# A change to a kernel

A Trainium2 kernel in raw Bass. Each change is traced through the code before it is run; then its result is given, and at the end why.

## The inputs

From the reference program:

~~~python
D_MODEL = 1024
BATCH = 1
SEQ = 256
DEPTH = 2
N_A_LAYERS = DEPTH // 2
N_B_LAYERS = DEPTH - N_A_LAYERS
PLE_DIM = 256
DN_ALPHA = (2.0 * DEPTH) ** 0.25
DN_BETA = (8.0 * DEPTH) ** -0.25
NORM_EPS = 1e-5
ML_HEADS = 8
ML_QK_DIM = D_MODEL // (2 * ML_HEADS)
ML_V_DIM = D_MODEL // ML_HEADS
ML_CHUNK = 64
ML_Q_END = ML_HEADS * ML_QK_DIM
ML_K_END = 2 * ML_HEADS * ML_QK_DIM
ML_V_END = ML_K_END + ML_HEADS * ML_V_DIM
ML_I_END = ML_V_END + ML_HEADS
ML_F_END = ML_I_END + ML_HEADS
ML_IN_COLS = ML_F_END + D_MODEL
MLA_HEADS = 8
MLA_NOPE_DIM = 128
MLA_ROPE_DIM = 64
MLA_V_DIM = 128
MLA_KV_RANK = 256
MLA_Q_RANK = 384
ROPE_THETA = 10000.0
ATTN_BLOCK = 128
PEER_HEADS = 8
PEER_N_KEYS = 128
PEER_N_EXPERTS = PEER_N_KEYS * PEER_N_KEYS
PEER_KEY_DIM = 256
PEER_HALF = PEER_KEY_DIM // 2
PEER_TOPK = 16
PEER_BLOCK = 128
DEPTH_2 = 1
HEAD_DIM = 64
NSA_HEADS = 8
NSA_KV_HEADS = 2
NSA_GROUP = NSA_HEADS // NSA_KV_HEADS
CMP_BLOCK = 32
CMP_STRIDE = 16
CMP_HIDDEN = 256
def setup_inputs(seed=0):
    out = dict(first_inputs(seed))
    for name, value in second_inputs(seed + 1).items():
        if name != "x":
            out[name + "_2"] = value
    return out
def setup_inputs(seed=0):
    import zlib
    import numpy as np
    out = dict(_drawn_inputs(seed))
    spreads = {}
    factors = {'a_hn_g': 3.746,
     'kv_norm_g': 7.147,
     'b_q_norm_g': 8.0,
     'cmp_pos_k_2': 48.537,
     'cmp_b1_k_2': 200.0,
     'cmp_pos_v_2': 3.539,
     'cmp_b1_v_2': 28.634,
     'conv_b_2': 5.374,
     'conv_ln_g_2': 2.997,
     'conv_ln_b_2': 8.0,
     'gla_b_alpha_2': 8.0,
     'gla_norm_g_2': 4.3,
     'ple_norm_g_2': 25.849,
     'cmp_w1_k_2': 2.677}
    for name, (base, spread) in spreads.items():
        noise = np.random.default_rng([zlib.crc32(name.encode()), seed]).standard_normal(out[name].shape)
        drawn = base * np.exp(spread * noise) if base else spread * noise
        out[name] = jnp.asarray(drawn.astype(out[name].dtype))
    for name, factor in factors.items():
        out[name] = (out[name] * factor).astype(out[name].dtype)
    return out
~~~

## The kernel

This version passes the check below. Parts that the changes do not touch are left out, as marked.

~~~python
import math
from contextlib import ExitStack
import concourse.bass as bass
import numpy as np
from concourse import mybir
F32 = mybir.dt.float32
I32 = mybir.dt.int32
U32 = mybir.dt.uint32
ALU = mybir.AluOpType
ACT = mybir.ActivationFunctionType
AX = mybir.AxisListType
P = 128
# ... lines 13 to 28 left out
GROUP = 4
QUAD = P // GROUP
NH, NKV, HD = 8, 2, 64
CB, CS, NCMP, CHID = 32, 16, 15, 256
# ... lines 33 to 48 left out
def constants():
    r, c = np.arange(P)[:, None], np.arange(P)[None, :]
    parts = {
        "ident": (r == c) * 1.0,
# ... lines 53 to 58 left out
        "spread": (r % QUAD == c[:, 0:QUAD]) * 1.0,
# ... lines 60 to 67 left out
    at, where = 0, {}
# ... lines 69 to 72 left out
def build(nc, a, consts, cwhere, scratch, out):
    ctx = ExitStack()
    with ctx:
        named = {}
        def sb(name, shape, dt=F32, stack=ctx):
            named[name] = named.get(name, 0) + 1
            name += f"_{named[name]}" if named[name] > 1 else ""
            return stack.enter_context(nc.sbuf_tensor(name, shape, dt))
        bank = [ctx.enter_context(nc.psum_tensor(f"bank{i}", [P, 512], F32)) for i in range(BANKS)]
# ... lines 82 to 98 left out
        ident = con("ident")
# ... lines 100 to 109 left out
        def tick(name, n=1):
            S(name)
            count[name] += n
            return sems[name], n
# ... lines 114 to 117 left out
        chain = {nc.vector: "dve_step", nc.scalar: "act_step", nc.gpsimd: "pool_step"}
# ... lines 119 to 129 left out
        def result(name):
            return bank[jobs[name][0]]
# ... lines 132 to 135 left out
        def bank_free(name):
            return S(f"bank_free{jobs[name][0]}")
# ... lines 138 to 219 left out
        mm, tr = nc.tensor.matmul, nc.tensor.transpose
        def mul(out_, lhsT, rhs, start, stop):
            return mm(out_, lhsT, rhs, start=start, stop=stop, skip_group_check=True)
        BOTH = tuple(range(TT))
        def pe_turn(pe, tag, src, wait_name, nk=KD, tiles=BOTH):
            for tt in tiles:
                if wait_name:
                    pe.wait_ge(*nth(wait_name, tt + 1))
                for g in range(0, nk, 4):
# ... lines 229 to 232 left out
                    for j in range(n):
                        last = tr(b[:, j * P:(j + 1) * P], src[:, tt, (g + j) * P:(g + j + 1) * P], ident)
# ... lines 235 to 243 left out
        def copy(e, o, i, scale=None):
            if e is nc.scalar:
                return nc.scalar.activation(o, i, ACT.Copy, scale=scale or 1.0)
            if scale:
                return nc.vector.tensor_scalar(o, i, scale, None, ALU.mult)
            return nc.vector.tensor_copy(o, i)
# ... lines 250 to 258 left out
        def pe_colpair(pe, w, name, rhs, starts, m=P, t=slice(0, T)):
# ... lines 260 to 269 left out
        def pe_vector(which, name):
            pick = ident[0:VECTORS, vector_of[which]:vector_of[which] + 1].broadcast_to([VECTORS, P])
# ... lines 272 to 276 left out
        def keep_warm(n, cols=512):
            for _ in range(n):
                mul(XP[:, 0:cols], ident, CN[:, 0:cols], True, True)
        def keep_warm_in_bank(name, n):
# ... lines 281 to 283 left out
            for x in range(n):
                last = mul(b[:, :], ident, CN[:, 0:512], True, True)
# ... lines 286 to 294 left out
        A = nc.scalar
# ... lines 296 to 316 left out
        def dve_residual(tag, scale, tiles=BOTH):
            for tt in tiles:
                for cb in range(2):
                    s = slice(cb * 512, cb * 512 + 512)
# ... lines 321 to 338 left out
        def dve_token_norm(tt, key, beside=0, meanwhile=None):
# ... lines 340 to 344 left out
            for i in range(2):
                s = slice(i * 512, (i + 1) * 512)
# ... lines 347 to 349 left out
            for i in range(2):
                s = slice(i * 512, (i + 1) * 512)
# ... lines 352 to 383 left out
        PE = nc.tensor
# ... lines 385 to 400 left out
        small_at, at = {}, 0
# ... lines 402 to 422 left out
        def store_and_load(block):
            @block.sync
            def _(sp):
                at, n_id = cwhere["ident"]
# ... lines 427 to 462 left out
        def logsig_steps(tmp, name):
            A.wait_ge(*nth(name + "_abs", 1))
            A.activation(tmp, tmp, ACT.Exp, scale=-1.0).then_inc(*tick("act_step"))
            A.wait_ge(*now("act_step"))
            A.activation(tmp, tmp, ACT.Ln, bias=1.0).then_inc(*tick(name + "_ln"))
            A.wait_ge(*now(name + "_ln"))
        def pe_keys(pe, tag):
            pe.wait_ge(*landed(f"keys{tag}"))
            w = slot_of(f"keys{tag}")
            for g in range(4):
# ... lines 473 to 475 left out
                for j in range(4):
                    last = tr(b[:, j * P:(j + 1) * P], w[:, 4 * g + j, :], ident)
# ... lines 478 to 484 left out
        def mlstm(block, st, KEYT):
# ... lines 486 to 506 left out
            def _(pe):
# ... lines 508 to 523 left out
                for s in "qk":
                    pe.wait_ge(*landed(f"a_{s}"))
                    w = slot_of(f"a_{s}")
                    for i in range(2):
                        pe_colpair(PE, w, f"{s}{i}", XT, [256 * i, 256 * i + 128])
                        if (s, i) == ("q", 0):
# ... lines 530 to 533 left out
                            for x in range(2):
                                for tt in range(TT):
                                    last = tr(b[0:MH, x * T + tt * P:x * T + (tt + 1) * P], GTOK[:, tt, x * MH:(x + 1) * MH], ident)
# ... lines 537 to 572 left out
                for i in range(TT):
                    tr(b[:, i * MH:(i + 1) * MH], GM[:, i * P:(i + 1) * P], ident[0:MH, 0:MH])
                for i in range(TT):
                    last = tr(b[:, (TT + i) * MH:(TT + i + 1) * MH], NMT[:, i * P:(i + 1) * P], ident[0:MH, 0:MH])
                last.then_inc(bank_ready("gt"), 1)
                for i in range(MH + 1):
                    if i < MH:
# ... lines 580 to 586 left out
                        r = slice(64 * (h % 2), 64 * (h % 2) + 64)
# ... lines 588 to 618 left out
            def _(act):
# ... lines 620 to 633 left out
                A.activation(GTS[:, :, :], b[:, 0:2 * MH].rearrange("p (t h) -> p t h", t=TT), ACT.Copy).then_inc(*tick("act_step"))
                A.wait_ge(*now("act_step"))
# ... lines 636 to 641 left out
                for h in range(MH):
# ... lines 643 to 646 left out
                    A.activation(WT[h % 2][:, 0:T], b[:, 0:T], ACT.Exp, bias=GTS[:, 0, h:h + 1]).then_inc(*tick("act_step"))
# ... lines 648 to 841 left out
        def pe_to_quads(src, name):
# ... lines 843 to 846 left out
            for k in range(GROUP):
                for q in range(GROUP):
                    last = mul(b[QUAD * k:QUAD * k + QUAD, q:GROUP * m:GROUP], ident[:, QUAD * q:QUAD * q + QUAD],
# ... lines 850 to 859 left out
        def spread(tt, x):
            part = Y[:, tt, :] if x == 2 else later["spread"][:, min(x, 2), :]
            return part.rearrange("p (j t) -> p j t", t=QUAD)
        def dve_spread(n, half):
            tt, name = passes[n][1], f"gv{half}"
            V.wait_ge(bank_ready(name), turn(name))
            for x in (2 * half, 2 * half + 1):
                gates = result(name)[:, QUAD * (x % 2):QUAD * (x % 2) + QUAD]
                V.tensor_tensor(spread(tt, x), con("spread").unsqueeze(1).broadcast_to([P, QUAD, QUAD]),
                                gates.unsqueeze(2).broadcast_to([P, QUAD, QUAD]), ALU.mult).then_inc(spread_ready, 1)
            V.wait_ge(spread_ready, 4 * (n // 2) + 2 * half + 2)
            V.sem_inc(bank_free(name), 1)
        def pe_share(n, g0=0, g1=PICKS // GROUP):
            accs, tt = (result("accA"), result("accB")), passes[n][1]
            for g in range(g0, g1):
                first, end = g == 0, g == PICKS // GROUP - 1
                x, j = divmod(GROUP * g, QUAD)
                PE.wait_ge(spread_ready, 4 * (n // 2) + x + 1)
                weights = spread(tt, x)
                for pair in ((0, 1), (2, 3)):
                    for q in pair:
                        PE.wait_ge(*arrived(n, GROUP * g + q))
                    for q in pair:
                        to, row = slice(QUAD * q, QUAD * q + QUAD), ROWBUF[slot(n, GROUP * g + q)]
# ... lines 884 to 886 left out
                    for q in pair:
                        to, row = slice(QUAD * q, QUAD * q + QUAD), ROWBUF[slot(n, GROUP * g + q)]
# ... lines 889 to 898 left out
        def dve_sums(n):
# ... lines 900 to 909 left out
            for i, name in enumerate(("accA", "accB")):
                V.wait_ge(bank_ready(name), turn(name))
                s = slice(i * 512, (i + 1) * 512)
# ... lines 913 to 916 left out
        def weigh(block, st, n):
# ... lines 918 to 920 left out
            halves = [slice(0, PICKS // 2), slice(PICKS // 2, PICKS)]
# ... lines 922 to 1006 left out
        def peer_route(block, st, l, tiles, tag, KEYT, KEYT1):
# ... lines 1008 to 1032 left out
            def best_pairs(tt, half):
                HH = PH // 2
                NP = HH * TOPK
                hs, ks = slice(half * HH, (half + 1) * HH), slice(half * NP, (half + 1) * NP)
                tv = TV[:, :, :].rearrange("p (h c) k -> p h c k", c=2)
                for c, i0, i1, nj in ((slice(0, 64), 0, 4, TOPK), (slice(64, NCAND), 4, TOPK, 4)):
# ... lines 1039 to 1084 left out
            def queries(w, tt, e):
                pe_colpair(PE, w, f"q{e}{tt}", XT, [P * x for x in range(4)], t=slice(tt * P, (tt + 1) * P))
# ... lines 1087 to 1122 left out
            def pick_half(tt, half):
                lists = slice(8 * half, 8 * half + 8)
# ... lines 1125 to 1135 left out
            def dve_residual_half(tt, cb):
                s, name = slice(cb * 512, cb * 512 + 512), f"o{cb}{tt}"
# ... lines 1138 to 1232 left out
        def embed(block, st, src, gate_key, proj_key, which, normed=False, tiles=BOTH):
# ... lines 1234 to 1239 left out
            def _(pe):
                params_here(pe)
                pe_turn(PE, "xt", src, None, tiles=tiles)
                for tt in tiles:
# ... lines 1244 to 1246 left out
                    for j in range(2):
                        last = tr(b[:, j * P:(j + 1) * P], PIN[:, which, tt, j * P:(j + 1) * P], ident)
# ... lines 1249 to 1286 left out
            def _(dve):
# ... lines 1288 to 1296 left out
                for cb in range(2):
                    for tt in tiles:
                        s = slice(cb * 512, cb * 512 + 512)
# ... lines 1300 to 1310 left out
        def mla(block, st, tt, KNT, VM, KRT):
# ... lines 1312 to 1332 left out
            t = slice(tt * P, (tt + 1) * P)
# ... lines 1334 to 1336 left out
            def _(pe):
# ... lines 1338 to 1349 left out
                for j in range(KVR // P):
                    tr(b[:, j * P:(j + 1) * P], CK[:, j * P:(j + 1) * P], ident)
                tr(b[0:ROPE, KVR:KVR + P], KRR[:, 0, :], ident).then_inc(bank_ready("ckt"), 1)
# ... lines 1353 to 1355 left out
                for j in range(QR // P):
                    last = tr(b[:, j * P:(j + 1) * P], CQ[:, j * P:(j + 1) * P], ident)
# ... lines 1358 to 1362 left out
                one = slice(0, P)
# ... lines 1364 to 1386 left out
                for e in range(2):
# ... lines 1388 to 1391 left out
                    for j in range(4):
                        last = tr(b[0:ROPE, j * P:(j + 1) * P], QRR[:, 4 * e + j, :], ident)
# ... lines 1394 to 1396 left out
                for i in range(AH + 2):
                    if i < AH:
# ... lines 1399 to 1404 left out
                        mul(b[:, n - P:n], ident, con("mask_q"), False, True).then_inc(bank_ready(f"s{h}"), 1)
                    if 1 <= i <= AH:
# ... lines 1407 to 1411 left out
                        for j in range(tt + 1):
                            last = tr(b[:, j * P:(j + 1) * P], PR[h % 2][:, j * P:(j + 1) * P], ident)
                        last.then_inc(bank_ready(f"t{h}"), 1)
                    if i >= 2:
# ... lines 1416 to 1420 left out
                        v = slice(h * AV, (h + 1) * AV)
# ... lines 1422 to 1436 left out
            def _(act):
# ... lines 1438 to 1451 left out
                copy(A, CKT[:, :, :], b[:, 0:KVR].rearrange("p (k t) -> p k t", k=2)).then_inc(*tick("act_step"))
# ... lines 1453 to 1574 left out
        def pe_turn_halves(tt, tag, src, wait_name, k=0):
            for g in range(2):
# ... lines 1577 to 1581 left out
                for j in range(4):
                    last = tr(b[:, j * P:(j + 1) * P], src[:, tt, (4 * g + j) * P:(4 * g + j + 1) * P], ident)
# ... lines 1584 to 1592 left out
        def act_rms(key, tiles, root=True):
# ... lines 1594 to 1609 left out
        def dve_rms(key, tiles, done="h_ready"):
# ... lines 1611 to 1616 left out
            for k, tt in enumerate(tiles):
                cells, root = rms_cells(tt)
                dve_rsqrt(key, tiles[-1], cells, root, k + 1)
                for i in range(2):
                    s = slice(i * 512, (i + 1) * 512)
# ... lines 1622 to 1626 left out
        def gain_turn(e, which, tt, g):
# ... lines 1628 to 1635 left out
            for j in range(4):
                k = 4 * g + j
                ins = A.activation(XT[:, k, tt * P:(tt + 1) * P], b[:, j * P:(j + 1) * P], ACT.Copy, scale=GAINS[:, k, v:v + 1])
                if j < 3:
                    ins.then_inc(*tick("act_step"))
# ... lines 1641 to 1644 left out
                gain_turn(A, which, tt, g)
        def act_rms_early(key, which, tt):
            act_turn_early(which, tt)
            act_rms(key, (tt,))
        def dve_rms_early(key, which, tt):
            if by_pool(tt):
                gain_turn(V, which, tt, 1)
            cells, root = rms_cells(tt)
            gather_some(3)
            V.wait_ge(*nth(key + "_sq", 1))
            V.tensor_scalar(cells, cells, 1.0 / D, EPS2, ALU.mult, ALU.add).then_inc(*tick(key + "_var"))
            gather_some(1)
            V.wait_ge(*now(key + "_var"))
            dve_rsqrt(key, tt, cells, root)
            if not by_pool(tt):
                V.sem_inc(S(key + "_rstd"), 1)
                count[key + "_rstd"] += 1
        def xt_split(tt):
            return ([(tt, 0), (tt, 1)], []) if not by_pool(tt) else ([(tt, 0)], [(tt, 1)])
        def xt_splits(tiles):
            if by_pool(tiles[-1]):
                return [(tt, 0) for tt in tiles], [(tt, 1) for tt in tiles]
            return [(tt, g) for tt in tiles for g in range(2)], []
        DK, DV = GK // GH, GV // GH
        NCH = T // GCH
        N0 = 7
        def tails():
            with ExitStack() as st:
                kept = {
                    "KS": sb("KS", [P, 2, NKV, T], F32, st), "VS": sb("VS", [P, 2, TT, NKV * HD], F32, st),
                    "CT": sb("CT", [P, 2, NKV, T], F32, st), "CH": sb("CH", [P, 2, CW - 1 + T], F32, st),
                    "STB": sb("STB", [P, 3, GV], F32, st), "QBD": sb("QBD", [P, GH, P], F32, st),
                    "AM": sb("AM", [P, GH, P], F32, st), "HID": sb("HID", [P, 2, 2, NKV, NCMP], F32, st),
                    "KCMP": sb("KCMP", [P, NKV, NCMP], F32, st), "VCMP": sb("VCMP", [NCMP, NKV, HD], F32, st),
                    "CWT": sb("CWT", [P, 2, 32], F32, st), "POST": sb("POST", [P, 2, CB // 2], F32, st),
                    "BIAS": sb("BIAS", [P, NH, STRIP], F32, st),
                }
                later["bias"] = (kept["BIAS"], meetings[0])
                phase(embed, X, "ple_gate10_", "ple_proj10", 1, tiles=(0,))
                for tt in range(TT):
                    if tt == 1:
                        phase(peer_done, 7)
                        phase(embed, X, "ple_gate11_", "ple_proj11", 1, tiles=(1,), with_pool=True)
                    with ExitStack() as own:
                        QT = sb("QT2", [P, NH // 2, P], F32, own)
                        NG = sb("NG", [P, NH, 3], F32, own)
                        phase(mixers_in, tt, QT, NG, kept, with_pool=by_pool(tt))
                        phase(nsa_attention, tt, QT, NG, kept)
                    phase(mixers_out, tt)
                    if tt == 0:
                        phase(weigh, 6)
                    phase(ffn, (tt,), with_pool=by_pool(tt))
                    if tt == 1:
                        finish(block, st)
        def mixers_in(block, st, tt, QT, NG, kept):
            KS, VS, CT, CH, STB, QBD, AM, HID, KCMP, VCMP, CWT, POST, BIAS = (kept[k] for k in (
                "KS", "VS", "CT", "CH", "STB", "QBD", "AM", "HID", "KCMP", "VCMP", "CWT", "POST", "BIAS"))
            t = slice(tt * P, (tt + 1) * P)
            j0, j1 = ((0, N0), (N0, NCMP))[tt]
            nb = j1 - j0
            chunks = (2 * tt, 2 * tt + 1)
            states = [c for c in chunks if c < NCH - 1]
            FLT = sb("FLT", [P, 2, CB // 2, NKV * nb], F32, st)
            SGC = sb("SGC", [P, 2, P], F32, st)
            CACC = sb("CACC", [P, 2, P], F32, st)
            CV = sb("CV", [P, CC], F32, st)
            CV2 = sb("CV2", [P, CC], F32, st)
            GAT = sb("GAT", [GR, P], F32, st)
            LX = sb("LX", [P, GK], F32, st)
            LA = sb("LA", [P, GK], F32, st)
            E1 = sb("E1", [P, P], F32, st)
            E2 = sb("E2", [P, P], F32, st)
            E3 = sb("E3", [P, P], F32, st)
            BS = sb("BS", [P, P], F32, st)
            QG = sb("QG", [P, P], F32, st)
            KG = sb("KG", [P, P], F32, st)
            KDC = sb("KDC", [P, P], F32, st)
            KDT = sb("KDT", [P, GK], F32, st)
            GVS = sb("GVS", [P, GV], F32, st)
            GRS = sb("GRS", [P, GV], F32, st)
# ... lines 1725 to 1731 stand in the diff
                def ready(name):
                    b = job(name)
                    if turn(name) > 1:
                        PE.wait_ge(bank_free(name), turn(name) - 1)
                    return b
                pe_vector("mix", "mix")
                if tt == 1:
                    keep_warm(1)
                if tt == 0:
                    b = ready("post")
                    for k in range(2):
                        last = tr(b[:, k * 16:(k + 1) * 16], CPOS[:, k, :], ident[0:CB // 2, 0:CB // 2])
                    last.then_inc(bank_ready("post"), 1)
                    b = ready("gains")
                    for k in range(KD):
                        last = tr(b[:, k * VECTORS:(k + 1) * VECTORS], VEC[:, k * P:(k + 1) * P], ident[0:VECTORS, 0:VECTORS])
                    last.then_inc(bank_ready("gains"), 1)
                    b = ready("cwt")
                    for k in range(2):
                        last = tr(b[:, k * 32:k * 32 + CW], CONVW[:, k * P:(k + 1) * P], ident[0:CW, 0:CW])
                    last.then_inc(bank_ready("cwt"), 1)
                pe_turn_halves(tt, "xt", Y, "h_ready")
                pe_turned((tt,), "xt")
                pe.wait_ge(*landed(f"n_in{tt}0"))
                w = slot_of(f"n_in{tt}0")
                pe_colpair(PE, w, "nq", XT, [0, 128, 256, 384], t=t)
                weight_read(f"n_in{tt}0", "nq")
                pe.wait_ge(*landed(f"n_in{tt}1"))
                w = slot_of(f"n_in{tt}1")
                pe_colpair(PE, w, "ck", XT, [0, 128], t=t)
                pe_colpair(PE, w, "ks0", XT, [256], t=t)
                pe_rows(PE, w, "vs0", XT, tt, 384, 128)
                weight_read(f"n_in{tt}1", "vs0")
                pe.wait_ge(*landed(f"n_in{tt}2"))
                w = slot_of(f"n_in{tt}2")
                pe_colpair(PE, w, "ks1", XT, [0], t=t)
                pe_rows(PE, w, "vs1", XT, tt, 128, 128 + 24)
                weight_read(f"n_in{tt}2", "vs1")
                pe.wait_ge(*landed(f"n_in{tt}3"))
                w = slot_of(f"n_in{tt}3")
                pe_colpair(PE, w, "conv", XT, [0, 128, 256, 384], t=t)
                weight_read(f"n_in{tt}3", "conv")
                pe.wait_ge(*landed(f"n_in{tt}4"))
                w = slot_of(f"n_in{tt}4")
                pe_colpair(PE, w, "gqk", XT, [0, 128], t=t)
                pe_rows(PE, w, "gv", XT, tt, 256, 256)
                weight_read(f"n_in{tt}4", "gv")
                pe.wait_ge(*landed(f"n_in{tt}5"))
                w = slot_of(f"n_in{tt}5")
                pe_colpair(PE, w, "ga", XT, [0], GR, t=t)
                pe_rows(PE, w, "gr", XT, tt, GR, 256)
                weight_read(f"n_in{tt}5", "gr")
                pe.wait_ge(bank_free("ga"), turn("ga"))
                b = ready("la")
                mul(b[:, 0:GK], GAT[:, :], WAL[:, :], True, True).then_inc(bank_ready("la"), 1)
                def hidden(k):
                    pe.wait_ge(*landed(f"w1{tt}{'kv'[k]}"))
                    w = slot_of(f"w1{tt}{'kv'[k]}")
# ... lines 1790 to 1803 stand in the diff
                    keep_warm(2)
                pe.wait_ge(*nth("decay_ready", 1))
                b = ready("gb")
                mul(b[:, 0:P], LA[:, :], con("tri"), True, True).then_inc(bank_ready("gb"), 1)
                hidden_turned(0)
                pe.wait_ge(*nth("conv_ready", 1))
                b = ready("cvt")
                for c in range(2):
                    last = tr(b[:, c * P:(c + 1) * P], CACC[:, c, :], ident)
                last.then_inc(bank_ready("cvt"), 1)
                if tt == 1:
                    keep_warm(2)
                pe.wait_ge(*nth("k_decayed", 1))
                b = ready("kdt")
                tr(b[:, 0:P], KDC[:, :], ident).then_inc(bank_ready("kdt"), 1)
                if tt == 1:
                    keep_warm(1)
                pe.wait_ge(*nth("q_spread", 1))
                b = ready("at")
                mul(b[:, :], KG[:, :], QBD[:, :, :], True, True).then_inc(bank_ready("at"), 1)
                pe.wait_ge(bank_free("kdt"), turn("kdt"))
                pe.wait_ge(bank_free("gv"), turn("gv"))
                for c in states:
                    r = slice(GCH * (c % 2), GCH * (c % 2) + GCH)
                    b = ready(f"sd{c}")
                    mul(b[:, 0:GV], KDT[r, :], GVS[r, :], True, True).then_inc(bank_ready(f"sd{c}"), 1)
                hidden(1)
                pe.wait_ge(bank_free("at"), turn("at"))
                for c in states:
                    pe.wait_ge(bank_free(f"sd{c}"), turn(f"sd{c}"))
                b = ready("go")
                for h in range(GH):
                    mul(b[:, h * DV:(h + 1) * DV], AM[:, h, :], GVS[:, h * DV:(h + 1) * DV], h == 0, False)
                for c in chunks:
                    if c:
                        r = GCH * (c % 2)
                        last = mul(b[r:r + GCH, 0:GV], QG[:, r:r + GCH], STB[:, c - 1, :], False, True)
                last.then_inc(bank_ready("go"), 1)
                hidden_turned(1)
                pe.wait_ge(bank_free("hid0"), turn("hid0"))
                pe.wait_ge(bank_free("hid1"), turn("hid1"))
                b = ready("kcmp")
                for t2 in range(2):
                    last = mul(b[0:HD, 0:NKV * nb], W2[:, 0, t2, :], HID[:, 0, t2, :, j0:j1], t2 == 0, t2 == 1)
                last.then_inc(bank_ready("kcmp"), 1)
                b = ready("vcmp")
                for g in range(NKV):
                    for t2 in range(2):
                        last = mul(b[0:j1, g * HD:(g + 1) * HD], HID[:, 1, t2, g, 0:j1], W2[:, 1, t2, :], t2 == 0, t2 == 1)
                last.then_inc(bank_ready("vcmp"), 1)
                if tt == 1:
                    keep_warm(3)
            @block.scalar
            def _(act):
                act_rms("mix", (tt,))
                if tt == 0:
                    A.wait_ge(bank_ready("post"), turn("post"))
                    b = result("post")
                    copy(A, POST[:, :, :], b[:, 0:32].rearrange("p (k j) -> p k j", k=2)).then_inc(bank_free("post"), 1)
                    A.wait_ge(bank_ready("gains"), turn("gains"))
                    v = vector_of["ffn"]
                    copy(A, GAINS[:, :, :], result("gains")[:, 0:KD * VECTORS].rearrange("p (k v) -> p k v", k=KD)[:, :, v:v + 2]).then_inc(bank_free("gains"), 1)
                    A.wait_ge(bank_free("gains"), turn("gains"))
                    A.wait_ge(bank_ready("cwt"), turn("cwt"))
                    b = result("cwt")
                    copy(A, CWT[:, :, 0:CW], b[:, 0:64].rearrange("p (k j) -> p k j", k=2)[:, :, 0:CW]).then_inc(bank_free("cwt"), 1)
                take_turn(A, "xt", XT, xt_split(tt)[0])
                A.wait_ge(bank_ready("nq"), turn("nq"))
                copy(A, QT[:, :, :], result("nq")[:, :].rearrange("p (k t) -> p k t", k=4), HD ** -0.5).then_inc(bank_free("nq"), 1)
                def spread(dst, src, name):
                    for head in range(NKV):
                        for half in range(2):
                            ins = copy(A, dst(slice(HD * half, HD * half + HD), head), src(slice(HD * head, HD * head + HD)))
                            if (head, half) == (1, 1):
                                ins.then_inc(bank_free(name), 1)
                            else:
                                ins.then_inc(*tick("act_step"))
                A.wait_ge(bank_ready("ck"), turn("ck"))
                b = result("ck")
                spread(lambda r, g: CT[r, :, g, t], lambda r: b[r, 0:2 * P].rearrange("p (k t) -> p k t", k=2), "ck")
                for s in range(2):
                    A.wait_ge(bank_ready(f"ks{s}"), turn(f"ks{s}"))
                    b = result(f"ks{s}")
                    spread(lambda r, g: KS[r, s, g, t], lambda r: b[r, 0:P], f"ks{s}")
                    A.wait_ge(bank_ready(f"vs{s}"), turn(f"vs{s}"))
                    b = result(f"vs{s}")
                    if s == 1:
                        A.activation(NG[:, :, :].rearrange("p h n -> p (h n)"), b[:, 128:152], ACT.Sigmoid).then_inc(*tick("gates_here"))
                    copy(A, VS[:, s, tt, :], b[:, 0:128]).then_inc(bank_free(f"vs{s}"), 1)
                A.wait_ge(bank_ready("conv"), turn("conv"))
                b = result("conv")
                A.activation(SGC[:, :, :], b[:, 256:512].rearrange("p (c t) -> p c t", c=2), ACT.Sigmoid).then_inc(*tick("conv_gate"))
                A.wait_ge(bank_ready("gqk"), turn("gqk"))
                b = result("gqk")
                copy(A, QG[:, :], b[:, 0:P], DK ** -0.5).then_inc(*tick("act_step"))
                copy(A, KG[:, :], b[:, P:2 * P]).then_inc(bank_free("gqk"), 1)
                A.wait_ge(bank_ready("gv"), turn("gv"))
                copy(A, GVS[:, :], result("gv")[:, 0:GV]).then_inc(bank_free("gv"), 1)
                A.wait_ge(bank_ready("ga"), turn("ga"))
                copy(A, GAT[:, :], result("ga")[0:GR, 0:P]).then_inc(bank_free("ga"), 1)
                A.wait_ge(bank_ready("gr"), turn("gr"))
                A.activation(GRS[:, :], result("gr")[:, 0:GV], ACT.Silu).then_inc(bank_free("gr"), 1)
                def take_hidden(k):
# ... lines 1907 to 1913 stand in the diff
                b = result("gb")
                copy(A, BS[:, :], b[:, 0:P]).then_inc(*tick("decay_sums"))
                A.wait_ge(*now("decay_sums"))
                A.activation(E1[:, :], b[:, 0:P], ACT.Exp).then_inc(*tick("act_step"))
                A.activation(E2[:, :], b[:, 0:P], ACT.Exp, scale=-1.0).then_inc(*tick("act_step"))
                for c in range(2):
                    s = slice(c * GCH, (c + 1) * GCH)
                    ins = A.activation(E3[:, s], b[:, s], ACT.Exp, scale=-1.0, bias=BS[:, (c + 1) * GCH - 1:(c + 1) * GCH])
                    if c == 0:
                        ins.then_inc(*tick("act_step"))
                    else:
                        ins.then_inc(bank_free("gb"), 1)
                A.wait_ge(bank_ready("kdt"), turn("kdt"))
                copy(A, KDT[:, :], result("kdt")[:, 0:P]).then_inc(bank_free("kdt"), 1)
                def silu_hidden(k):
                    A.wait_ge(bank_ready(f"hid{k}"), turn(f"hid{k}"))
                    b = result(f"hid{k}")
                    for t2 in range(2):
                        o = HID[:, k, t2, :, j0:j1]
                        i = b[:, t2 * 32:t2 * 32 + NKV * nb].rearrange("p (g j) -> p g j", g=NKV)
                        ins = A.activation(o, i, ACT.Silu, bias=B1[:, k, t2:t2 + 1])
                        if t2 == 0:
                            ins.then_inc(*tick("act_step"))
                        else:
                            ins.then_inc(bank_free(f"hid{k}"), 1)
                silu_hidden(0)
                take_hidden(1)
                if not by_pool(tt):
                    act_root("conv_var", 1, "conv_root", conv_cells, conv_root)
                silu_hidden(1)
                A.wait_ge(*nth("conv_normed", 1))
                A.activation(Y[:, tt, 512:512 + CC], CV2[:, :], ACT.Silu).then_inc(*tick("act_step"))
                if not by_pool(tt):
                    act_root("gla_var", 1, "gla_root", GST[:, 0, :], GST[:, 1, :])
                A.wait_ge(bank_ready("kcmp"), turn("kcmp"))
                b = result("kcmp")[0:HD, 0:NKV * nb].rearrange("p (g j) -> p g j", g=NKV)
                copy(A, KCMP[0:HD, :, j0:j1], b).then_inc(*tick("act_step"))
                copy(A, KCMP[HD:P, :, j0:j1], b).then_inc(bank_free("kcmp"), 1)
                A.wait_ge(bank_ready("vcmp"), turn("vcmp"))
                b = result("vcmp")
                copy(A, VCMP[0:j1, :, :], b[0:j1, 0:NKV * HD].rearrange("p (g d) -> p g d", g=NKV)).then_inc(bank_free("vcmp"), 1)
                A.wait_ge(bank_free("kcmp"), turn("kcmp"))
                A.wait_ge(bank_free("vcmp"), turn("vcmp"))
            @block.vector
            def _(dve):
                params_here(dve)
                dve_rms("mix", (tt,))
                if tt == 0:
                    for c in range(2):
                        V.memset(CH[:, c, 0:CW - 1], 0.0).then_inc(*tick("dve_step"))
                    for buf in (QBD, AM, STB):
                        V.memset(buf[:], 0.0).then_inc(*tick("dve_step"))
                    V.wait_ge(*now("dve_step"))
                take_turn(V, "xt", XT, xt_split(tt)[1])
                gather_some(10)
                V.wait_ge(bank_free("ck"), turn("ck"))
                if tt == 0:
                    V.wait_ge(bank_free("post"), turn("post"))
                for k in range(2):
                    for g in range(NKV):
                        for half in range(2):
                            r = slice(HD * half, HD * half + HD)
                            row = CT[r, k, g, CS * j0 + half:CS * j0 + half + 1]
                            blocks = bass.AP(row.tensor, row.offset, [list(row.ap[0]), [2, CB // 2], [CS, nb]])
                            pos = POST[r, k, :].unsqueeze(2).broadcast_to([HD, CB // 2, nb])
                            V.tensor_tensor(FLT[r, k, :, g * nb:(g + 1) * nb], blocks, pos, ALU.add).then_inc(*tick("blocks_ready"))
                        gather_some(1)
                gather_some(8)
                V.wait_ge(bank_ready("conv"), turn("conv"))
                V.wait_ge(*nth("conv_gate", 1))
                if tt == 0:
                    V.wait_ge(bank_free("cwt"), turn("cwt"))
                ca = result("conv")[:, 0:256].rearrange("p (c t) -> p c t", c=2)
                V.tensor_tensor(CH[:, :, CW - 1 + tt * P:CW - 1 + (tt + 1) * P], ca, SGC[:, :, :], ALU.mult).then_inc(bank_free("conv"), 1)
                V.wait_ge(bank_free("conv"), turn("conv"))
                def conv_steps(j_from, j_to):
                    for j in range(j_from, j_to):
                        for c in range(2):
                            x = CH[:, c, tt * P + j:tt * P + j + P]
                            if j == 0:
# ... lines 1994 to 2029 left out
                for h in range(GH):
                    r = slice(DK * h, DK * h + DK)
# ... lines 2032 to 2049 left out
                for c in states:
# ... lines 2051 to 2053 left out
                    for h in range(GH):
                        r, s = slice(DK * h, DK * h + DK), slice(h * DV, (h + 1) * DV)
# ... lines 2056 to 2104 left out
        def nsa_attention(block, st, tt, QT, NG, kept):
# ... lines 2106 to 2130 left out
            def pe_last_input(i):
                if tt == 0:
                    return
                if i == 0:
# ... lines 2135 to 2137 left out
                    for j in range(2):
                        last = tr(b[:, j * P:(j + 1) * P], PIN[:, 2, 0, j * P:(j + 1) * P], ident)
# ... lines 2140 to 2167 left out
            def _(pe):
                for i in range(NH + 2):
                    if i < NH:
                        h, g = i, i // (NH // NKV)
                        r = slice(HD * (h % 2), HD * (h % 2) + HD)
# ... lines 2173 to 2184 left out
                    if 1 <= i <= NH:
# ... lines 2186 to 2191 left out
                        for j in range(tt + 1):
                            tr(b[:, j * P:(j + 1) * P], p[:, j * P:(j + 1) * P], ident)
                        tr(b[0:nc, T:T + P], p[:, 2 * n:2 * n + nc], ident).then_inc(bank_ready(f"ts{h}"), 1)
# ... lines 2195 to 2197 left out
                        for j in range(tt + 1):
                            last = tr(b[:, j * P:(j + 1) * P], p[:, n + j * P:n + (j + 1) * P], ident)
                        last.then_inc(bank_ready(f"tw{h}"), 1)
                    if i >= 2:
                        h = i - 2
                        g = h // (NH // NKV)
                        v = slice(g * HD, (g + 1) * HD)
# ... lines 2205 to 2220 left out
            def _(act):
                for i in range(NH + 1):
                    if i < NH:
                        h = i
                        A.wait_ge(*nth("max_ready", h + 1))
                        for x, (k, c, w, _, _, _) in enumerate(groups):
                            ins = A.activation(PR[h % 2][:, c:c + w], PR[h % 2][:, c:c + w], ACT.Exp, bias=MX[:, h, k:k + 1], accum_out=SM[:, h, k:k + 1])
                            ins.then_inc(*tick("probs_ready" if x == 2 else "act_step"))
                    if i >= 1:
# ... lines 2230 to 2234 left out
                        copy(A, PTS[h % 2][:, 0, :], b[:, 0:n]).then_inc(*tick("act_step"))
# ... lines 2236 to 2280 left out
        def add_to_x(names, tt, rows):
            for cb, name in enumerate(names):
                s = slice(cb * 512, cb * 512 + 512)
# ... lines 2284 to 2310 left out
        def ffn(block, st, tiles):
# ... lines 2312 to 2317 left out
            def _(pe):
                def turn_step(e):
                    for x, tt in enumerate(tiles):
# ... lines 2321 to 2325 left out
                        for j in range(wide[e] // P):
                            last = tr(b[:, j * P:(j + 1) * P], SG[tt][e % 2][:, j * P:(j + 1) * P], ident)
# ... lines 2328 to 2330 left out
                for e in range(steps):
# ... lines 2332 to 2338 left out
                    if e == 3 and tiles == (1,):
                        pe.wait_ge(*nth("first_tile_sum", 1))
                        pick = ident[0:VECTORS, vector_of["fin"]:vector_of["fin"] + 1].broadcast_to([VECTORS, P])
# ... lines 2342 to 2389 left out
            def close_first(e):
# ... lines 2391 to 2397 left out
                if e == 3:
# ... lines 2399 to 2403 left out
                    for i in range(2):
                        s = slice(i * 512, (i + 1) * 512)
# ... lines 2406 to 2426 left out
        def finish(block, st):
            SG = sb("SG", [P, D], F32, st)
            PTT = sb("PTT", [P, 2, P], F32, st)
            halves = [slice(0, 512), slice(512, 1024)]
            sums, total, root = (stat[:, 14:15], stat[:, 15:16]), stat[:, 14:15], stat[:, 52:53]
            @block.tensor
            def _(pe):
# ... lines 2434 to 2437 left out
                for j in range(2):
                    last = tr(b[:, j * P:(j + 1) * P], PIN[:, 2, 1, j * P:(j + 1) * P], ident)
# ... lines 2440 to 2559 left out
~~~

## The check

Each version is built for the chip and then run in the instruction-level simulator with its race detector on. The run must end, and the outputs must be finite and agree with the reference within bounds. A version can fail by a data race, a semaphore race, a deadlock, NaN or inf, wrong values, a read of memory that it has not written, or a refusal by the build. The simulator fills memory that was never written with NaN and refuses most reads of bytes that still belong to an earlier tile. The race detector takes semaphore waits and drains, with what follows from them, as order. Queue order serves between TensorE's matmuls and transposes, except in the row-tile case below; on another engine it does not order a compute instruction's write after an earlier compute instruction's read, whatever the distance. It also counts as data races, when nothing orders them, two engines on one PSUM bank and 32-partition quadrant, reads included; two matmuls from different row tiles of one tiling mode into one bank and quadrant; and two Pool instructions in which different Q7 cores both read or both write the same 16 partitions, the cores being counted from each operand's start partition. A wait on an engine's compute instruction covers its earlier compute instructions. Most reads of SBUF or PSUM bytes last written under another tensor's name are refused, padding included.

## Change 1, to the kernel above

~~~diff
--- before.py
+++ after.py
@@ -1725,7 +1725,7 @@
             GO = sb("GO", [P, GV], F32, st)
             GSQ = sb("GSQ", [P, GV], F32, st)
             GST = sb("GST", [P, 2, GH], F32, st)
-            HX = sb("HX", [NKV * nb, CHID], F32, st)
+            HX = sb("HX", [2 * QUAD, P], F32, st)
             conv_cells, conv_root = stat[:, 8 + tt:9 + tt], stat[:, 54 + tt:55 + tt]
             @block.tensor
             def _(pe):
@@ -1790,14 +1790,16 @@
                     pe.wait_ge(*nth("blocks_ready", 4 * (k + 1)))
                     b = ready(f"hx{k}")
                     for j in range(CB // 2):
-                        last = mul(b[0:NKV * nb, 0:CHID], FLT[:, k, j, :], w[:, j, :], j == 0, j == 15)
+                        for t2 in range(2):
+                            last = mul(b[QUAD * t2:QUAD * t2 + NKV * nb, 0:P], FLT[:, k, j, :], w[:, j, t2 * P:(t2 + 1) * P], j == 0, j == 15)
                     last.then_inc(bank_ready(f"hx{k}"), 1)
                     weight_read(f"w1{tt}{'kv'[k]}", f"hx{k}")
                 def hidden_turned(k):
                     pe.wait_ge(bank_free(f"hx{k}"), turn(f"hx{k}"))
                     b = ready(f"hid{k}")
                     for t2 in range(2):
-                        last = tr(b[:, t2 * 32:t2 * 32 + NKV * nb], HX[:, t2 * P:(t2 + 1) * P], ident[0:NKV * nb, 0:NKV * nb])
+                        r = slice(QUAD * t2, QUAD * t2 + NKV * nb)
+                        last = tr(b[:, r], HX[r, :], ident[r, r])
                     last.then_inc(bank_ready(f"hid{k}"), 1)
                 hidden(0)
                 if tt == 1:
@@ -1907,7 +1909,8 @@
                     A.wait_ge(bank_ready(f"hx{k}"), turn(f"hx{k}"))
                     if k > 0:
                         A.wait_ge(bank_ready(f"hid{k - 1}"), turn(f"hid{k - 1}"))
-                    copy(A, HX[:, :], result(f"hx{k}")[0:NKV * nb, 0:CHID]).then_inc(bank_free(f"hx{k}"), 1)
+                    copy(A, HX[0:NKV * nb, :], result(f"hx{k}")[0:NKV * nb, 0:P]).then_inc(*tick("act_step"))
+                    copy(A, HX[QUAD:QUAD + NKV * nb, :], result(f"hx{k}")[QUAD:QUAD + NKV * nb, 0:P]).then_inc(bank_free(f"hx{k}"), 1)
                 logsig_steps(LA[:, :], "decay")
                 take_hidden(0)
                 A.wait_ge(bank_ready("gb"), turn("gb"))
~~~

### Trace

1. The hunks.
- Hunk 1: `HX` goes from `[NKV * nb, CHID]` to `[64, 128]`.
- Hunk 2: `hidden(k)` becomes two interleaved accumulation groups in bank `hx{k}`, at partitions `32*t2`, columns 0:128, reading `FLT` and column halves of `w`. In `hidden_turned`, the transposes read `HX[r, :]` and `ident[r, r]` and write `b[:, r]` of bank `hid{k}`.
- Hunk 3: `take_hidden` makes two ScalarE copies from `hx{k}` into `HX`. The first ticks `act_step`, the second `bank_free(hx{k})`.

2. Sizes. `QUAD = 128 // 4 = 32`. For tt=0, `j0, j1 = 0, 7`, so nb=7 and `NKV*nb = 14`. For tt=1, nb=8 and `NKV*nb = 16`. `HX` shrinks from 1024 to 512 bytes per partition, so space is no concern.

3. The matmuls, tt=0.
- j=0, t2=0: out `b[0:14, 0:128]`, `FLT[:, k, 0, :]` is [128,14], `w[:, 0, 0:128]`, start.
- j=0, t2=1: out `b[32:46, 0:128]`, `w[:, 0, 128:256]`, start.
- j=7: both accumulate.
- j=15: both stop, and `last` is the t2=1 matmul.

Does the second start clear the first group's bits? The Trainium skill, "PSUM — Partial Sum Buffer", states that a first matmul clears the bank only on the quadrants it writes, and that groups in different quadrants of one bank are independent. Group 0 lies in quadrant 0 and group 1 in quadrant 1, also for tt=1 (0:16, 32:48). The sums stay intact.

4. Do these two groups conflict on TensorE? Both take operands from partition 0 with K=128, so they share one row tile and differ only in column tile (0 and 32). Queue order serves. Matmuls complete in program order, so `last.then_inc(bank_ready(f"hx{k}"), 1)` covers all 32. The increment count is still one, and `weight_read` follows as before.

5. The copies. After `A.wait_ge(bank_ready(f"hx{k}"), ...)`, the first copy reads PSUM partitions 0:14 and writes `HX[0:14]`. The second reads 32:46 and writes `HX[32:46]`. These are exactly the partitions the matmuls wrote, starting at 0 and 32. The two destinations are disjoint. `pe.wait_ge(bank_free(f"hx{k}"), ...)` waits on the second copy, which covers the earlier one. For k=1, the overwrite of `HX` is held by `A.wait_ge(bank_ready(f"hid{k - 1}"), ...)`, incremented by the last transpose of k=0.

6. The added `act_step` tick. `tick` raises `count`, and `logsig_steps`, next on the engine for k=0, waits with `now("act_step")`. The definition of `now` is left out. Neighbouring code such as `spread` and `silu_hidden` ticks this name a varying number of times and the printed waits go through `now`, so the waited value moves with the count. All increments come from one queue. No semaphore fault shows here.

7. Reads of `HX`. `HX[0:14]` and `HX[32:46]` are both written under that name before the transposes. Partitions 14:32 and 46:64 are never read. `ident[32:46, 32:46]` is a 14×14 identity starting at the same partition as `HX[r]`, so the operand pair is consistent. The output columns `b[:, 0:14]` and `b[:, 32:46]` match the read `b[:, t2 * 32:t2 * 32 + NKV * nb]` in `silu_hidden`. The values agree with the old layout.

8. The row tiles of the transposes. Before the change, both read `HX[:, ...]` and `ident[0:14, 0:14]` from partition 0, which is one row tile. Now:
- t2=0: operands at partitions 0:14, K=14, row tile 0, out `b[0:128, 0:14]`.
- t2=1: operands at partitions 32:46, K=14, row tile 32, out `b[0:128, 32:46]`.

The Trainium skill, "TensorE: Matmul & The Clock Gate", states that a transpose is a matmul and that the row of the tile position follows the operands' start partition in SBUF. Both have the same K and the same 128 output partitions, so they use one tiling mode. Both write bank `hid{k}` on all four quadrants.

9. Does anything order the two? In the loop `last = tr(b[:, r], HX[r, :], ident[r, r])` only the last carries an increment. No `wait_ge` or drain stands between t2=0 and t2=1. The waits on `bank_free(hx{k})` and in `ready` precede both. Queue order does not serve across row tiles, and disjoint columns do not help, because the conflict is per bank and quadrant. The Trainium skill, "PSUM — Partial Sum Buffer", states that different row tiles may not access one bank at the same time and that software must synchronise them. This is a PSUM conflict, first at tt=0 in `hidden_turned(0)`.

10. Weighing. The build has nothing printed to refuse: all starts are at 0 or 32 and the shapes match. Accumulation bits, `HX` coverage and semaphore counts close in steps 3 to 7. The unordered pair of steps 8 and 9 exists on every schedule. The forecast is a data race between the two transposes into bank `hid0`.

Verdict before the run: it fails with a data race (chance of passing: 7 in 100).

### Result

The version failed with a data race.

~~~text
PsumBankConflict: PSUM bank conflict (core 0): PE WRITE(bank1) and the earlier PE WRITE(bank1) both use PSUM bank 1, partitions 0-31, and nothing orders them: the earlier instruction is PE instruction #2469 and engine PE is only synchronized with PE instructions through #2467. PSUM collision: two Tensor Engine matmuls from different row tiles (stationary operands at SBUF partitions 0 and 32, tiling mode 32x128) write the same PSUM bank quadrant (partitions 0-127 and 0-127) without ordering. The PE array runs different row tiles of one tiling mode concurrently; on trn2 this is NRT error 1004 (PSUM_COLLISION) at 4 or more fp32 columns per matmul and silently wrong sums at 1-2 columns.
Prior Instruction I-11078 :  PE Matmult wait:S[bank_free1]>=43 out=[dt.float32@bank1_set:[[512, 128], [1, 14]]] in=[dt.float32@CN_set:[[512, 14], [1, 14]], dt.float32@HX_set:[[128, 14], [1, 128]]] start_tensor_calc=True stop_tensor_calc=True is_transpose=True tile_size=(32, 128) tile_position=(0, 0) 
Current Instruction I-11079 :  PE Matmult out=[dt.float32@bank1_set+32:[[512, 128], [1, 14]]] in=[dt.float32@CN_set+16416:[[512, 14], [1, 14]], dt.float32@HX_set+4096:[[128, 14], [1, 128]]] start_tensor_calc=True stop_tensor_calc=True is_transpose=True tile_size=(32, 128) tile_position=(32, 0)  update:S[bank_ready1]++1
~~~

## Trying a fix

Step 9 found this fault: I-11078 and I-11079, at tile positions (0, 0) and (32, 0), are the two unordered transposes into `hid0`, here bank 1. A repair can supply order or one row tile; placing both halves of `HX` at partition 0 needs no new semaphore.

~~~diff
--- before.py
+++ after.py
@@ -1726,5 +1726,5 @@
             GSQ = sb("GSQ", [P, GV], F32, st)
             GST = sb("GST", [P, 2, GH], F32, st)
-            HX = sb("HX", [2 * QUAD, P], F32, st)
+            HX = sb("HX", [NKV * nb, CHID], F32, st)
             conv_cells, conv_root = stat[:, 8 + tt:9 + tt], stat[:, 54 + tt:55 + tt]
             @block.tensor
@@ -1799,6 +1799,5 @@
                     b = ready(f"hid{k}")
                     for t2 in range(2):
-                        r = slice(QUAD * t2, QUAD * t2 + NKV * nb)
-                        last = tr(b[:, r], HX[r, :], ident[r, r])
+                        last = tr(b[:, t2 * 32:t2 * 32 + NKV * nb], HX[:, t2 * P:(t2 + 1) * P], ident[0:NKV * nb, 0:NKV * nb])
                     last.then_inc(bank_ready(f"hid{k}"), 1)
                 hidden(0)
@@ -1910,6 +1909,6 @@
                     if k > 0:
                         A.wait_ge(bank_ready(f"hid{k - 1}"), turn(f"hid{k - 1}"))
-                    copy(A, HX[0:NKV * nb, :], result(f"hx{k}")[0:NKV * nb, 0:P]).then_inc(*tick("act_step"))
-                    copy(A, HX[QUAD:QUAD + NKV * nb, :], result(f"hx{k}")[QUAD:QUAD + NKV * nb, 0:P]).then_inc(bank_free(f"hx{k}"), 1)
+                    copy(A, HX[:, 0:P], result(f"hx{k}")[0:NKV * nb, 0:P]).then_inc(*tick("act_step"))
+                    copy(A, HX[:, P:2 * P], result(f"hx{k}")[QUAD:QUAD + NKV * nb, 0:P]).then_inc(bank_free(f"hx{k}"), 1)
                 logsig_steps(LA[:, :], "decay")
                 take_hidden(0)
~~~

Both transposes now take their operands from partition 0, so queue order serves, while the paired matmuls on column tiles 0 and 32 stay. The copies fill disjoint column halves of `HX`, and the increment counts do not move. `HX` returns to its passing size. The new point is a ScalarE copy from partition 32 to partition 0; `spread` already moves data between partition starts, so the risk is small. A later fault hidden so far is the remaining doubt. Chance of passing: 93 in 100.

The patched version passed the check.

The run confirms that with both transposes reading from partition 0 the conflict is gone, and that the ScalarE copy from partition 32 to 0 builds and gives right values; the patched version was not run on a chip. The patch cures the fault. It gives up the `[2 * QUAD, P]` layout of `HX` and the transposes at two row tiles, and keeps the paired matmuls. That `hid0` is bank 1 rests on left-out lines.

## Why change 1 failed

The deciding rule comes from the message and is the one cited in step 9: different row tiles of one tiling mode must not write one bank and quadrant at once, and software must order them. Before the change both transposes also wrote one bank, but both read from partition 0, one row tile, where queue order serves. A chip would be harmed: the message gives error 1004 from 4 fp32 columns per matmul, and these have 14 (not run on a chip).

The trace in hindsight. Step 6 is false in one point: `logsig_steps(LA[:, :], "decay")` stands before `take_hidden(0)`, not after it, so its wait on `now("act_step")` comes ahead of the added tick, and the next line after `take_hidden(0)` is `A.wait_ge(bank_ready("gb"), turn("gb"))`. The slip did not affect the verdict. Steps 8 and 9 decided it. The 14 columns in the message fix tt=0; that the bank is `hid0`, as step 10 says, is likely but not named.

Step 6 rested on the left-out `now`, and step 4 on the left-out `weight_read`. The patched version keeps the interleaved matmuls at PSUM partitions 0 and 32 and the added `act_step` tick, so steps 3 and 4 and the conclusion of step 6 hold in the simulator. The trace named no second fault, and the run of the patched version showed none.

To carry over. When a change alters the SBUF start partition of a small-K matmul's or transpose's operands, list the neighbouring TensorE writes into the same PSUM bank and quadrant. If their row tiles differ within one tiling mode, check for a semaphore wait or drain between them, because disjoint columns and queue order do not separate them.
